# A change to a kernel

A Trainium2 kernel in raw Bass. Each change is traced through the code before it is run; then its result is given, and at the end why.

## The inputs

From the reference program:

~~~python
D_MODEL = 1024
BATCH = 1
SEQ = 1024
DEPTH = 2
N_MIXERS = 2
HEAD_DIM = 64
N_ATTN_HEADS = D_MODEL // (2 * HEAD_DIM)
ATTN_QK_DIM = 2 * N_ATTN_HEADS * HEAD_DIM
ATTN_V_DIM = N_ATTN_HEADS * 2 * HEAD_DIM
NA_HEADS = D_MODEL // HEAD_DIM
GRID_W = 64
NA_KH = 8
NA_KW = 16
D_FF = 2816
CONV_W = 3
Q_BLOCK = 128
LN_EPS = 1e-5
RMS_EPS = 1e-5
kernel_name = "hybrid_diffattn_natten_convffn_deepnorm"
_drawn_inputs = setup_inputs
def setup_inputs(seed: int = 0) -> dict:
    key = jax.random.key(seed)
    ks = jax.random.split(key, 20)
    n_a = (DEPTH + 1) // 2
    n_b = DEPTH // 2
    beta = (8.0 * DEPTH) ** -0.25
    sd = D_MODEL ** -0.5
    nrm = jax.random.normal
    x = nrm(ks[0], (BATCH, SEQ, D_MODEL), jnp.float32)
    attn_w_qk = nrm(ks[1], (n_a, D_MODEL, 2 * ATTN_QK_DIM), jnp.float32) * sd
    attn_w_v = nrm(ks[2], (n_a, D_MODEL, ATTN_V_DIM), jnp.float32) * (sd * beta)
    attn_w_qkv = jnp.concatenate([attn_w_qk, attn_w_v], axis=-1)
    attn_w_o = nrm(ks[3], (n_a, ATTN_V_DIM, D_MODEL), jnp.float32) * (ATTN_V_DIM ** -0.5 * beta)
    attn_lambda = nrm(ks[4], (n_a, 4, HEAD_DIM), jnp.float32) * 0.1
    attn_subln_g = 1.0 + 0.02 * nrm(ks[5], (n_a, 2 * HEAD_DIM), jnp.float32)
    na_dim = NA_HEADS * HEAD_DIM
    na_w_qk = nrm(ks[6], (n_b, D_MODEL, 2 * na_dim), jnp.float32) * sd
    na_w_v = nrm(ks[7], (n_b, D_MODEL, na_dim), jnp.float32) * (sd * beta)
    na_w_qkv = jnp.concatenate([na_w_qk, na_w_v], axis=-1)
    na_b_qkv = 0.01 * nrm(ks[8], (n_b, 3 * na_dim), jnp.float32)
    na_rpb = 0.05 * nrm(ks[9], (n_b, NA_HEADS, 2 * NA_KH - 1, 2 * NA_KW - 1), jnp.float32)
    na_w_o = nrm(ks[10], (n_b, na_dim, D_MODEL), jnp.float32) * (na_dim ** -0.5 * beta)
    na_b_o = 0.01 * nrm(ks[11], (n_b, D_MODEL), jnp.float32)
    ffn_w_in = nrm(ks[12], (DEPTH, D_MODEL, 2 * D_FF), jnp.float32) * (sd * beta)
    ffn_b_in = 0.01 * nrm(ks[13], (DEPTH, 2 * D_FF), jnp.float32)
    ffn_conv_w = nrm(ks[14], (DEPTH, CONV_W, 2 * D_FF), jnp.float32) * (CONV_W ** -0.5)
    ffn_conv_b = 0.01 * nrm(ks[15], (DEPTH, 2 * D_FF), jnp.float32)
    ffn_w_out = nrm(ks[16], (DEPTH, D_FF, D_MODEL), jnp.float32) * (D_FF ** -0.5 * beta)
    ffn_b_out = 0.01 * nrm(ks[17], (DEPTH, D_MODEL), jnp.float32)
    ln_g = 1.0 + 0.02 * nrm(ks[18], (DEPTH, 2, D_MODEL), jnp.float32)
    ln_b = 0.02 * nrm(ks[19], (DEPTH, 2, D_MODEL), jnp.float32)
    return {"x": x, "attn_w_qkv": attn_w_qkv, "attn_w_o": attn_w_o,
            "attn_lambda": attn_lambda, "attn_subln_g": attn_subln_g,
            "na_w_qkv": na_w_qkv, "na_b_qkv": na_b_qkv, "na_rpb": na_rpb,
            "na_w_o": na_w_o, "na_b_o": na_b_o,
            "ffn_w_in": ffn_w_in, "ffn_b_in": ffn_b_in, "ffn_conv_w": ffn_conv_w,
            "ffn_conv_b": ffn_conv_b, "ffn_w_out": ffn_w_out, "ffn_b_out": ffn_b_out,
            "ln_g": ln_g, "ln_b": ln_b}
def setup_inputs(seed=0):
    import zlib
    import numpy as np
    out = dict(_drawn_inputs(seed))
    spreads = {}
    factors = {'attn_lambda': 24.162,
     'attn_subln_g': 8.0,
     'na_b_qkv': 8.0,
     'na_rpb': 49.261,
     'na_b_o': 8.0,
     'ffn_b_in': 25.325,
     'ffn_conv_b': 26.348,
     'ffn_b_out': 5.55}
    for name, (base, spread) in spreads.items():
        noise = np.random.default_rng([zlib.crc32(name.encode()), seed]).standard_normal(out[name].shape)
        drawn = base * np.exp(spread * noise) if base else spread * noise
        out[name] = __import__('jax').numpy.asarray(drawn.astype(out[name].dtype))
    for name, factor in factors.items():
        out[name] = (out[name] * factor).astype(out[name].dtype)
    return out
~~~

## The kernel

This version passes the check below. Parts that the changes do not touch are left out, as marked.

~~~python
import math
from contextlib import ExitStack
import concourse.bass as bass
from concourse import mybir
F32 = mybir.dt.float32
F32R = mybir.dt.float32r
ALU = mybir.AluOpType
ACT = mybir.ActivationFunctionType
P = 128
# ... lines 10 to 15 stand in the diff
class Mem:
    def __init__(self, nc, ctx, prefix):
        self.nc, self.ctx, self.prefix, self.sems = nc, ctx, prefix, []
        ctx.callback(self.clear)
# ... lines 20 to 22 left out
    def sb(self, name, shape, dt=F32):
        return self.ctx.enter_context(self.nc.sbuf_tensor(f"{self.prefix}_{name}", shape, dt))
# ... lines 25 to 29 left out
    def ps(self, name, shape):
        return self.ctx.enter_context(self.nc.psum_tensor(f"{self.prefix}_{name}", shape, F32))
    def sem(self, name):
        self.sems.append(self.nc.alloc_semaphore(f"{self.prefix}_{name}"))
        return self.sems[-1]
def column_tile(w, start):
    return w.rearrange("(k p) n -> p k n", p=P)[:, :, bass.ds(start, P)]
class Prefetch:
    def __init__(self, m, wraw, tiles):
        self.wraw, self.tiles, self.done = wraw, tiles, m.sem("prefetched")
    def start(self, sp):
        for slot, src in enumerate(self.tiles):
            dst = self.wraw[:, slot]
            if len(src.shape) == 3:
                dst = dst.rearrange("p (k n) -> p k n", n=src.shape[2])
            sp.dma_start(dst, src).then_inc(self.done, 16)
# ... lines 46 to 57 stand in the diff
    def low(self, pool, k):
# ... lines 59 to 65 stand in the diff
    H = D // P
    QT = S // P
    NH = S // BANK
    QW = 2 * P
    STRIP = 2 * S - P
# ... lines 71 to 80 left out
    with ExitStack() as ctx:
        m = Mem(nc, ctx, "da")
        wraw = shared_raw[:].rearrange("p s (k n) -> p s k n", k=KT)
        prefetch = Prefetch(m, shared_raw, next_tiles)
        wh = m.sb("wh", [P, 3, KT, P], F32R)
        wl = m.sb("wl", [P, 3, KT, P], F32R)
        raw = m.sb("raw", [P, 3, S])
# ... lines 88 to 99 left out
        og = m.sb("og", [P, 2, QW])
        diag = m.sb("diag", [P, 2, P])
        ostage = m.sb("ostage", [P, 2, QW])
# ... lines 103 to 116 left out
        Sc = [m.ps(f"S{c}", [P, S]) for c in range(2)]
        tb = m.ps("tb", [P, QT, P])
# ... lines 119 to 125 stand in the diff
        ORDER = [0, 2, 4, 1, 3, 5]
        ident_zero, ident_ready = m.sem("ident_zero"), m.sem("ident_ready")
# ... lines 128 to 130 left out
        w_high, w_low = m.sem("w_high"), m.sem("w_low")
# ... lines 132 to 140 left out
        pv_done, og_ready, sq_ready, sum_done, ms_ready, rms_ready, diag_ready, spread, o_ready = (
# ... lines 142 to 144 left out
        o_stored = [m.sem(f"o_stored{i}") for i in range(2)]
# ... lines 146 to 155 left out
        def _(sp):
# ... lines 157 to 176 left out
            sp.dma_start(rows[:, :, LEFT:LEFT + rpb.shape[2]],
                         rpb.rearrange("h r c -> (h r) c").rearrange("(a p) c -> p a c", p=NR // 2)).then_inc(rows_in, 16)
            sp.dma_start(lamv[:], lam_vec.rearrange("(o a) d -> o (a d)", o=1).to_broadcast([P, 4 * DH])).then_inc(consts_in, 16)
            sp.dma_start(gsub[:, 0:1], subln_g.rearrange("(p o) -> p o", o=1)).then_inc(consts_in, 16)
            def store_table(a):
                sp.wait_ge(rows_in, 16)
                sp.dma_start(Z.rearrange("h r (g w) -> (h r) g w", w=P)[a * NR // 2:(a + 1) * NR // 2],
                             rows[:, a].unsqueeze(1).to_broadcast([NR // 2, Z.shape[2] // P, P])).then_inc(z_stored, 16)
# ... lines 185 to 191 stand in the diff
                    store(h - 1, 2)
# ... lines 193 to 202 stand in the diff
            head(0, True, True, True)
            with sp.Fori(1, H - 3) as h:
                head(h, False, True, True)
            head(H - 3, False, True, False)
            store_table(0)
            head(H - 2, False, False, False)
            store_table(1)
            sp.wait_ge(w_low, 3 * H)
            prefetch.start(sp)
            sp.wait_ge(stack_low, 4 * H)
# ... lines 213 to 224 stand in the diff
            nc.gpsimd.memset(ident[:], 0.0).then_inc(ident_zero, 1)
            pool.wait_ge(ident_zero, 1)
            nc.gpsimd.affine_select(out=ident[:], in_=ident[:], compare_op=ALU.not_equal, fill=1.0, base=0,
                                    pattern=[[-1, P]], channel_multiplier=1).then_inc(ident_ready, 1)
            nc.gpsimd.memset(rows[:], 0.0).then_inc(rows_zeroed, 1)
            nc.gpsimd.iota(strip[:], pattern=[[-1, STRIP]], base=S - P, channel_multiplier=1,
# ... lines 231 to 260 left out
            def last_head():
# ... lines 262 to 273 left out
            def head(h, first, split_next, split_last):
                for t in range(QT):
                    if t or not first:
                        scale_map(8 * h + t - 1, (t - 1) % 2)
                    if t == 0 and split_last:
                        split(h + 1, 2)
                    if split_next and t in (3, 6):
                        split(h + 2, t // 3 - 1)
                    if t % 2 == 0 and (t >= 4 or not first):
                        root(4 * h + t // 2 - 2)
                    if t == QT - 1:
                        double_k(h + 1, (scaled, 8 * h + QT - 1))
                    if t == QT - 1:
                        hold(pool, biased[1], 8 * h + QT, pool_passed)
                        nc.gpsimd.tensor_scalar(strip[:], strip[:], 0.5, 1.0, ALU.mult, ALU.mult).then_inc(strip_ready, 1)
# ... lines 289 to 301 left out
        def _(pe):
# ... lines 303 to 385 left out
            def last_head():
# ... lines 387 to 415 left out
            def head(h, first):
                done = 0
                for t in range(QT):
                    if t:
                        score(h, t)
                    if t % 2 == 0 and (t > 2 or not first):
                        square_sum(4 * h + t // 2 - 2, pb)
                    if t % 2 and (t > 3 or not first):
                        spread_rms(4 * h + t // 2 - 2, pb)
                    if t == 3:
                        turn_map(h, 1)
                    if t == 0:
                        project(h + 1, 0, 0, EARLY)
                        pe.wait_ge(kh_dup, 2 * h + 2)
                        pe.wait_ge(kl_dup, 2 * h + 2)
                        pe.wait_ge(stack_low, 4 * h + 4)
                        score(h, t)
                        project(h + 1, 0, EARLY, CHUNKS[0] - EARLY)
                    else:
                        project(h + 1, done // (3 * KT), done % (3 * KT), CHUNKS[t])
                    done += CHUNKS[t]
                    if t == 1 and not first:
                        weigh(h - 1, 3)
                    elif t in PV_STEPS and t > 1:
                        weigh(h, PV_STEPS[t])
                    if t == 2:
                        turn_v(h)
                    elif t:
                        turn_map(h, t - 1)
                    elif not first:
                        turn_map(h - 1, QT - 1)
# ... lines 447 to 473 left out
        def _(act):
# ... lines 475 to 503 left out
            def last_head():
# ... lines 505 to 520 left out
                late_map(QT - 2)
                ready.high(act, 0)
# ... lines 523 to 528 stand in the diff
                nc.scalar.activation(sq[:], pb[:, 0:QW], ACT.Square).then_inc(sq_ready, 1)
                nc.scalar.activation(og[:, q % 2], pb[:, 0:QW], ACT.Copy, scale=gsub[:, 1:2]).then_inc(og_ready, 1)
            def stacks(h, after):
# ... lines 532 to 534 left out
                for c in range(2):
                    a = slice(c * DH, (c + 1) * DH)
                    nc.scalar.activation(KH[a, c], raw[a, 1], ACT.Copy).then_inc(stack_high, 1)
                    nc.scalar.activation(QS[a, c], raw[a, 0], ACT.Copy).then_inc(stack_high, 1)
            def head(h, first):
                for t in range(QT):
                    n = 8 * h + t
                    if t in TAKE and t:
                        if TAKE[t] == 0:
                            act.wait_ge(stack_low, 4 * h + 4)
                        if TAKE[t] == 4:
                            act.wait_ge(turned, 9 * h + 2)
                        take(h + 1, TAKE[t])
                    if t == 0 and not first:
                        take(h, TAKE[0])
                    if t % 2 == 0 and (t > 2 or not first):
                        ready_o(4 * h + t // 2 - 2, t // 2)
                    if t >= 2:
                        take_map(h, t - 2)
                    elif not first:
                        take_map(h - 1, t + QT - 2)
                    if t == QT - 1:
                        stacks(h + 1, True)
                    for c in range(2):
                        if t == 2 and c == 1:
                            if not first:
                                act.wait_ge(pv_done, 4 * h)
                            take_high(9 * h + 1, Vh[:])
                        act.wait_ge(biased[c], n + 1)
                        if t >= 2:
                            act.wait_ge(turned, t_index(h, t - 2) + 1)
                        elif not first:
                            act.wait_ge(turned, t_index(h - 1, t + QT - 2) + 1)
                        nc.scalar.activation(E[:, t % 2, c], Sc[c][:], ACT.Exp, scale=-1.0, bias=mn[:, t % 2, c:c + 1],
                                             accum_out=den[:, t % 2, c:c + 1]).then_inc(exped[c], 1)
# ... lines 570 to 590 left out
        def _(dve):
            def x_low_part(t):
                dve.wait_ge(x_high, t + 1)
                at = (slice(None), slice(None), slice(t * P, (t + 1) * P))
# ... lines 595 to 602 left out
            nc.vector.tensor_scalar(gsub[:, 1:2], gsub[:, 0:1], 1.0 - lambda_init, None, ALU.mult).then_inc(g_ready, 1)
            def take_low(i, high, out):
                dve.wait_ge(t_high, i + 1)
                nc.vector.tensor_tensor(out=out, in0=tb[:], in1=high.bitcast(F32), op=ALU.subtract).then_inc(t_low, 1)
            def take_map(h, qt):
                at = (slice(None), (qt // 2) % 2, slice(None), slice((qt % 2) * P, (qt % 2 + 1) * P))
                take_low(t_index(h, qt), ATh[at], ATl[at])
            def combine(n, b):
                dve.wait_ge(scaled, n + 1)
                nc.vector.scalar_tensor_tensor(out=E[:, b, 0], in0=E[:, b, 0], scalar=rden[:, b, 0:1], in1=E[:, b, 1],
                                               op0=ALU.mult, op1=ALU.add).then_inc(combined, 1)
# ... lines 614 to 622 stand in the diff
            def stacks(h):
                for c in range(2):
                    a, b = slice(c * DH, (c + 1) * DH), slice((1 - c) * DH, (2 - c) * DH)
                    dve.wait_ge(stack_high, 4 * h + 2 * c + 1)
                    nc.vector.tensor_tensor(out=KL[a, c], in0=raw[a, 1], in1=KH[a, c].bitcast(F32),
                                            op=ALU.subtract).then_inc(stack_low, 1)
                    dve.wait_ge(stack_high, 4 * h + 2 * c + 2)
                    nc.vector.tensor_tensor(out=QS[b, c], in0=raw[a, 0], in1=QS[a, c].bitcast(F32),
                                            op=ALU.subtract).then_inc(stack_low, 1)
# ... lines 632 to 644 left out
            def late_map(n):
                at = (slice(None), (n + QT) // 2 % 2, slice(None), slice((n % 2) * P, (n % 2 + 1) * P))
                take_low(late_index(n), ATh[at], ATl[at])
            def last_head():
# ... lines 649 to 670 left out
                combine(8 * h + QT - 1, 1)
                late_map(QT - 2)
# ... lines 673 to 678 stand in the diff
            def head(h, first):
                for t in range(QT):
                    n = 8 * h + t
                    if t or not first:
                        combine(n - 1, (t - 1) % 2)
                    if t >= 2:
                        take_map(h, t - 2)
                    elif not first:
                        take_map(h - 1, t + QT - 2)
                    if t >= 5 and t % 2 == 1:
                        finish_o(h, (t - 5) // 2, pb)
                    elif t % 2 == 1 and not first:
                        finish_o(h - 1, (t + 3) // 2, pb)
                    if t == 0:
                        dve.wait_ge(strip_ready, h + 1)
                    bias_maps(n, t)
                    if t % 2 == 0 and (t >= 4 or not first):
                        mean_square(4 * h + t // 2 - 2, pb)
                    if t == 2:
                        take_low(9 * h + 1, Vh[:], Vl[:])
                    if t == QT - 1:
                        stacks(h + 1)
                    invert(n, t)
# ... lines 702 to 709 left out
class Norm:
    EPS = 1e-5
    def __init__(self, nc, m, X, g, b, XTh, XTl, ident, turned_psum, finished, gb=None):
        self.nc, self.X, self.g, self.b = nc, X, g, b
        self.XTh, self.XTl, self.ident, self.tp, self.finished = XTh, XTl, ident, turned_psum, finished
        TT, self.D = X.shape[1:]
        self.gb = m.sb("gb", [P, 2, self.D]) if gb is None else gb
        self.stats = m.sb("stats", [P, self.D // BANK, 6])
        self.mv = m.sb("mv", [P, TT, 2])
        self.ve = m.sb("ve", [P, TT])
        self.rstd = m.sb("rstd", [P, TT])
        self.power = m.sb("power", [P, 1])
        self.gb_in = m.sem("gb_in")
        self.power_set = m.sem("power_set")
        self.stats_done = m.sem("stats_done")
        self.mv_done = m.sem("mv_done")
        self.ve_done = m.sem("ve_done")
        self.rooted = m.sem("rooted")
        self.gained = m.sem("gained")
        self.scaled = m.sem("scaled")
        self.shifted, self.finished_y = m.sem("shifted"), m.sem("finished_y")
        self.turned = m.sem("turned")
        self.high_done = m.sem("high_done")
        self.low_done = m.sem("low_done")
# ... lines 734 to 782 left out
    def high(self, act, t):
        act.wait_ge(self.turned, t + 1)
        self.nc.scalar.activation(self.XTh[:, :, t * P:(t + 1) * P], self.tp[t % 2][:], ACT.Copy).then_inc(self.high_done, 1)
    def low(self, dve, t):
        dve.wait_ge(self.high_done, t + 1)
# ... lines 788 to 794 stand in the diff
        m = Mem(nc, ctx, name)
        prefetch = Prefetch(m, raw, next_tiles)
        oraw = m.sb("oraw", [P, 2, S])
        bias = m.sb("bias", [P, D])
        pg = [m.ps(f"pg{i}", [P, D]) for i in range(2)]
        tp = [m.ps(f"tp{i}", [P, KT, P]) for i in range(2)]
        FIRST = 4
        sums = [pg[0][:], pg[1][:], tp[0][:].rearrange("p k n -> p (k n)"), tp[1][:].rearrange("p k n -> p (k n)")]
        sums += [pg[t % 2][:] for t in range(FIRST, TT)]
        FINISHED = (TT - 2, TT - 1)
        norm = Norm(nc, m, X, g, b, XTh, XTl, ident, tp, FINISHED)
        w_in = [m.sem(f"w_in{i}") for i in range(2)]
# ... lines 807 to 813 stand in the diff
        NORMS = {4: [3], 5: [4], 6: [5, 6], 7: [7]}
        TURNS = {4: [0], 5: [1, 2], 6: [3, 4], 7: [5, 6, 7]}
        @block.sync
        def _(sp):
            def load_head(k):
                sp.dma_start(oraw[:, k % 2], OT[k * P:(k + 1) * P, :]).then_inc(o_in[k % 2], 16)
# ... lines 820 to 831 stand in the diff
                sp.dma_start(X[:, t], x[t * P:(t + 1) * P, :]).then_inc(x_in[t], 16)
# ... lines 833 to 835 left out
            prefetch.start(sp)
            prefetch.wait(sp)
        @block.gpsimd
# ... lines 839 to 847 stand in the diff
            if b_o is not None:
                pool.wait_ge(bias_in, 16)
                for t in range(FIRST - 1):
                    biased(t)
            pool.wait_ge(norm.gb_in, 32)
            for t in range(TT):
                norm.root(pool, t)
                if b_o is not None and t == 0:
                    biased(FIRST - 1)
# ... lines 857 to 859 left out
            prefetch.wait(pool)
# ... lines 861 to 888 stand in the diff
                    products(t, k)
# ... lines 890 to 893 left out
        @block.scalar
# ... lines 895 to 906 stand in the diff
                norm.scale(act, t)
            for t in range(FIRST, TT):
# ... lines 909 to 911 left out
                for u in TURNS[t]:
# ... lines 913 to 922 stand in the diff
                dve.wait_ge(product, t + 1)
                dve.wait_ge(x_in[t], 16)
                nc.vector.scalar_tensor_tensor(out=X[:, t], in0=X[:, t], scalar=alpha, in1=sums[t], op0=ALU.mult,
                                               op1=ALU.add).then_inc(summed, 1)
            def normed(t):
                dve.wait_ge(summed, t + 1)
                if b_o is not None:
                    if t >= FIRST:
                        if t == FIRST:
                            dve.wait_ge(bias_in, 16)
                        nc.vector.tensor_tensor(out=X[:, t], in0=X[:, t], in1=bias[:], op=ALU.add).then_inc(with_bias, 1)
# ... lines 934 to 948 left out
def ffn_stage(nc, name, w_in_d, b_in, conv_w, conv_b, w_out, b_out, g, b, x_out, X, XTh, XTl, ident, alpha, last_layer,
              wraw, WH, WL, WHf, next_tiles):
    D = w_in_d.shape[0]
    FF = w_out.shape[0]
    KT, TT, FT = D // P, X.shape[1], FF // P
    HK = KT // 2
    S = TT * P
# ... lines 956 to 958 left out
    GROUPS = FT // 2 - 2
    OUTS = TT * (D // BANK)
    LAST = GROUPS * OUTS
    SLOTS = 4
# ... lines 963 to 965 left out
    with ExitStack() as ctx:
        m = Mem(nc, ctx, name)
        prefetch = None if last_layer else Prefetch(m, wraw, next_tiles)
# ... lines 969 to 972 left out
        H = m.sb("H", [P, 2, S + 2])
# ... lines 974 to 1228 left out
            def products(out, r, f0, n, first, last_f):
                t, half = r // 2, r % 2
                for f in range(f0, f0 + n):
                    (ah, al), (wh, wl, _) = a_slot(f), d_slot(f)
                    for j, (a, w) in enumerate(((ah, wh), (ah, wl), (al, wh))):
                        last = nc.tensor.matmul(out, a[:, t * P:(t + 1) * P], w[:, half * BANK:(half + 1) * BANK],
                                                start=(f == first and j == 0), stop=(f == last_f and j == 2))
                return last
# ... lines 1237 to 1426 left out
        def _(dve):
            def mix_lower(c):
                for half in range(2):
                    dve.wait_ge(mix_high, 2 * c + half + 1)
                    at = slice(2 * half, 2 * half + 2)
                    high, low = places[c]
                    nc.vector.tensor_tensor(out=low[:, at], in0=po[:, at], in1=high[:, at].bitcast(F32),
                                            op=ALU.subtract).then_inc(mix_low, 1)
            def add(r):
                t, half = r // 2 % TT, r % 2
                at = X[:, t, half * BANK:(half + 1) * BANK]
# ... lines 1438 to 1455 left out
            def low(f):
                dve.wait_ge(a_high, f + 1)
                high, out = a_slot(f)
# ... lines 1459 to 1564 left out
            def add_last(r):
                t, half = r // 2, r % 2
                at = X[:, t, half * BANK:(half + 1) * BANK]
                dve.wait_ge(down_done, LAST + r + 1)
                nc.vector.tensor_tensor(out=at, in0=last_bank(r), in1=at, op=ALU.add).then_inc(added, 1)
            for t in range(TT):
                add_last(2 * t)
                add_last(2 * t + 1)
                dve.wait_ge(added, LAST + 2 * t + 2)
# ... lines 1574 to 1577 left out
                if t >= 4 and not last_layer:
                    norm.low(dve, t - 4)
# ... lines 1580 to 1586 stand in the diff
    H = D // P
    ROWS = S // GW
    QT = S // P
# ... lines 1590 to 1593 left out
    WIDE = KH_ * GW
    KB = WIDE // P
# ... lines 1596 to 1603 left out
    with ExitStack() as ctx:
        m = Mem(nc, ctx, "na")
        wraw = shared_raw[:].rearrange("p s (k n) -> p s k n", k=KT)
        prefetch = Prefetch(m, shared_raw, next_tiles)
        wh = m.sb("wh", [P, 3, KT, P], F32R)
        wl = m.sb("wl", [P, 3, KT, P], F32R)
        raw = m.sb("raw", [P, 3, S])
# ... lines 1611 to 1622 left out
        ostage = m.sb("ostage", [DH, 2, BANK])
# ... lines 1624 to 1634 left out
        w_high, w_low = m.sem("w_high"), m.sem("w_low")
# ... lines 1636 to 1644 left out
        qz_ready = [m.sem(f"qz_ready{c}") for c in range(2)]
        scored, biased, exped, inverted, scaled = (m.sem(x) for x in ("scored", "biased", "exped", "inverted", "scaled"))
# ... lines 1647 to 1653 stand in the diff
        def t_index(h, s):
            return TURNS * h + (s if s < 2 else s + 2)
        def v_index(h, part):
            return TURNS * h + 2 + part
        def halves(c):
            return slice(c * DH, (c + 1) * DH), slice((1 - c) * DH, (2 - c) * DH)
# ... lines 1660 to 1662 left out
        def _(sp):
# ... lines 1664 to 1673 left out
            def store(h, q):
                sp.wait_ge(o_ready, 8 * h + 2 * q + 2)
                sp.dma_start(OT[bass.ds(h * P + (q // 2) * DH, DH), (q % 2) * BANK:(q % 2 + 1) * BANK],
                             ostage[:, q % 2]).then_inc(o_stored[q % 2], 16)
# ... lines 1678 to 1683 left out
            for h in range(H):
                if h + 1 < H:
                    load(h + 1, 2)
                if h:
                    store(h - 1, 2)
                    load_table(h, 1)
# ... lines 1690 to 1701 stand in the diff
                    sp.wait_ge(stack_low[1], 2 * H)
# ... lines 1703 to 1713 stand in the diff
                pool.wait_ge(w_in[j % 2], 16 * (2 * h + j // 2) if j % 2 == 0 else 16 * h)
                pool.wait_ge(proj_done, 6 * h + 2 * j - 4)
                pool.wait_ge(w_low, 3 * h + j)
                nc.gpsimd.tensor_scalar(wh[:, j], wraw[:, j % 2], 1.0, 1.0, ALU.mult, ALU.mult).then_inc(w_high, 1)
                pool.wait_ge(w_high, 3 * h + j + 1)
                nc.gpsimd.tensor_tensor(out=wl[:, j], in0=wraw[:, j % 2], in1=wh[:, j].bitcast(F32),
                                        op=ALU.subtract).then_inc(w_low, 1)
            tables = [0]
            def table(h, c):
# ... lines 1723 to 1729 left out
                for r in range(2):
                    at = slice(r * GW, (r + 1) * GW)
# ... lines 1732 to 1753 left out
            def cross_v(h, s):
                pool.wait_ge(t_low, v_index(h, 1) + 1)
                pool.wait_ge(scaled, STEPS * h + s + 1)
                for r in range(2):
                    at, tile = slice(r * GW, (r + 1) * GW), KB * (1 - r)
# ... lines 1759 to 1767 left out
            for r in range(2):
                low, high = colmask[r * GW:(r + 1) * GW, 0:GW - KW], colmask[r * GW:(r + 1) * GW, KW:GW]
# ... lines 1770 to 1780 left out
            for h in range(H):
                for s in range(STEPS):
# ... lines 1783 to 1790 left out
                    if s == 7 and h + 1 < H:
# ... lines 1792 to 1797 stand in the diff
                        double_k(h + 1, 0, scaled, STEPS * h + s + 1)
# ... lines 1799 to 1801 left out
            for k in range(READY_HEADS):
                ready.low(pool, k)
        @block.tensor
        def _(pe):
# ... lines 1806 to 1822 left out
            def score(h, s):
# ... lines 1824 to 1839 left out
                if wraps[qt]:
                    for r in range(2):
                        q = QZ[:, c, qt - WRAP0, r]
                        at = lo + r * WIDE
# ... lines 1844 to 1854 left out
            def turn_v(h, part):
# ... lines 1856 to 1859 left out
                for k in range(KB):
                    at = (part * KB + k) * P
                    last = nc.tensor.transpose(tb[i % 2][:, k, :], raw[:, 2, at:at + P], ident[:])
                last.then_inc(turned, 1)
            def weigh(h, s):
# ... lines 1865 to 1881 left out
                if wraps[qt]:
                    for r, v in enumerate((V[:, v0, c], Vx[:, qt - WRAP0, c])):
                        at = slice(r * GW, (r + 1) * GW)
# ... lines 1885 to 1916 left out
        def _(act):
# ... lines 1918 to 1932 left out
            def high(h, s):
# ... lines 1934 to 1964 left out
            for h in range(H):
                for s in range(STEPS):
# ... lines 1967 to 1988 left out
                    if s == 3:
                        high_v(h, 0)
# ... lines 1991 to 1996 stand in the diff
                if s < 2:
                    high(*back(H, s, 2))
# ... lines 1999 to 2001 left out
        def _(dve):
            def low(h, s):
                step, i = STEPS * h + s, t_index(h, s)
                dve.wait_ge(t_high, i + 1)
                nc.vector.tensor_tensor(out=PT[:, step % 3, :, 1], in0=tb[i % 2][:],
                                        in1=PT[:, step % 3, :, 0].bitcast(F32), op=ALU.subtract).then_inc(t_low, 1)
            def low_v(h, part):
                i, at = v_index(h, part), slice(part * KB, (part + 1) * KB)
                dve.wait_ge(t_high, i + 1)
                nc.vector.tensor_tensor(out=V[:, at, :, 1], in0=tb[i % 2][:].rearrange("p k (c d) -> p k c d", c=2),
                                        in1=V[:, at, :, 0].bitcast(F32), op=ALU.subtract).then_inc(t_low, 1)
            def add_o(h, s):
                i = 8 * h + s // 2
                dve.wait_ge(o_half, i + 1)
                if i:
# ... lines 2017 to 2028 stand in the diff
                dve.wait_ge(stack_high[c], 2 * h + 2)
                nc.vector.tensor_tensor(out=QS[b, c], in0=raw[a, 0], in1=QS[a, c].bitcast(F32),
                                        op=ALU.subtract).then_inc(stack_low[c], 1)
                nc.vector.tensor_tensor(out=KL[a, c], in0=raw[a, 1], in1=KH[a, c].bitcast(F32),
                                        op=ALU.subtract).then_inc(stack_low[c], 1)
                dve.wait_ge(stack_low[c], 2 * h + 2)
                nc.vector.tensor_copy(KL[b, c], KL[a, c].bitcast(F32)).then_inc(kl_dup[c], 1)
            for j in range(3):
                dve.wait_ge(w_high, j + 1)
# ... lines 2038 to 2071 left out
def build(nc, x, attn_w_qkv, attn_w_o, attn_lambda, attn_subln_g, na_w_qkv, na_b_qkv, na_rpb, na_w_o, na_b_o,
          ffn_w_in, ffn_b_in, ffn_conv_w, ffn_conv_b, ffn_w_out, ffn_b_out, ln_g, ln_b, out):
    _, S, D = x.shape
    GW, KROWS, KCOLS = 64, 8, 16
    depth = ffn_w_in.shape[0]
    alpha = (2.0 * depth) ** 0.25
    lambda_init = 0.8 - 0.6
    x_dram, out_dram = x[0], out[0]
    OT = nc.dram_tensor("heads_t", [D, S], F32, kind="Internal").ap()
    x1 = nc.dram_tensor("x_mid", [S, D], F32, kind="Internal").ap()
    Z = nc.dram_tensor("rpb_rows", [na_rpb.shape[1], na_rpb.shape[2], GW * P], F32, kind="Internal").ap()
# ... lines 2083 to 2106 stand in the diff
_INS = ["x", "attn_w_qkv", "attn_w_o", "attn_lambda", "attn_subln_g", "na_w_qkv", "na_b_qkv", "na_rpb", "na_w_o",
        "na_b_o", "ffn_w_in", "ffn_b_in", "ffn_conv_w", "ffn_conv_b", "ffn_w_out", "ffn_b_out", "ln_g", "ln_b"]
# ... lines 2109 to 2122 left out
~~~

## The check

Each version is built for the chip and then run in the instruction-level simulator with its race detector on. The run must end, and the outputs must be finite and agree with the reference within bounds. A version can fail by a data race, a semaphore race, a deadlock, NaN or inf, wrong values, a read of memory that it has not written, or a refusal by the build. The simulator fills memory that was never written with NaN and refuses most reads of bytes that still belong to an earlier tile.

## Change 1, to the kernel above

~~~diff
--- before.py
+++ after.py
@@ -10,6 +10,8 @@
 BANK = 512
 LEFT = 48
 READY_HEADS = 2
+WEIGHT_SLOT = 5
+TAIL_SLOT = 6
 def hold(eng, sem, value, passed):
     eng.wait_ge(sem, value)
     eng.sem_inc(passed, 1)
@@ -46,12 +48,21 @@
     def wait(self, eng):
         eng.wait_ge(self.done, 16 * len(self.tiles))
 class FirstHeads:
-    def __init__(self, nc, m, raw, OT, XTh, XTl, tiles):
+    def __init__(self, nc, m, raw, OT, XTh, XTl, tiles, weights, prefetch):
+        self.weights, self.prefetch = weights, prefetch
+        self.weight_rounded, self.weight_split = m.sem("weight_rounded"), m.sem("weight_split")
         self.nc, self.raw, self.OT, self.XTh, self.XTl, self.tiles = nc, raw, OT, XTh, XTl, tiles
         self.heads_in, self.heads_high, self.heads_low = m.sem("heads_in"), m.sem("heads_high"), m.sem("heads_low")
     def load(self, sp):
         for k in range(self.tiles):
             sp.dma_start(self.raw[:, k], self.OT[k * P:(k + 1) * P, :]).then_inc(self.heads_in, 16)
+    def weight_high(self, act):
+        self.prefetch.wait(act)
+        self.nc.scalar.activation(self.XTh[:, WEIGHT_SLOT], self.weights, ACT.Copy).then_inc(self.weight_rounded, 1)
+    def weight_low(self, eng, engine):
+        eng.wait_ge(self.weight_rounded, 1)
+        engine.tensor_tensor(out=self.XTl[:, WEIGHT_SLOT], in0=self.weights, in1=self.XTh[:, WEIGHT_SLOT].bitcast(F32),
+                             op=ALU.subtract).then_inc(self.weight_split, 1)
     def high(self, act, k):
         act.wait_ge(self.heads_in, 16 * self.tiles)
         self.nc.scalar.activation(self.XTh[:, k], self.raw[:, k], ACT.Copy).then_inc(self.heads_high, 1)
@@ -59,7 +70,7 @@
         pool.wait_ge(self.heads_high, k + 1)
         self.nc.gpsimd.tensor_tensor(out=self.XTl[:, k], in0=self.raw[:, k], in1=self.XTh[:, k].bitcast(F32),
                                      op=ALU.subtract).then_inc(self.heads_low, 1)
-def diff_attention_stage(nc, x, w_qkv, lam_vec, subln_g, rpb, Z, OT, XTh, XTl, ident, S, lambda_init, shared_raw, next_tiles):
+def diff_attention_stage(nc, x, w_qkv, lam_vec, subln_g, rpb, Z, OT, XTh, XTl, ident, S, lambda_init, shared_raw, next_tiles, tail):
     D = w_qkv.shape[0]
     KT = D // P
     DH = 64
@@ -119,7 +130,7 @@
         pa = m.ps("pa", [P, BANK])
         pb = m.ps("pb", [P, BANK])
         LAST = H - 1
-        ready = FirstHeads(nc, m, raw, OT, XTh, XTl, READY_HEADS)
+        ready = FirstHeads(nc, m, raw, OT, XTh, XTl, READY_HEADS, shared_raw[:, 0], prefetch)
         late_v = [x[:, KT - 1].rearrange("p (k n) -> p k n", n=P) for x in (XTh, XTl)]
         places = [c[:].rearrange("p (k n) -> p k n", n=P) for c in Sc] + [tb[:]]
         xp = [places[t % 3] for t in range(QT)]
@@ -185,7 +196,7 @@
             def store(h, q):
                 sp.wait_ge(o_ready, 4 * h + q + 1)
                 sp.dma_start(OT[bass.ds(h * P, P), q * QW:(q + 1) * QW], ostage[:, q % 2]).then_inc(o_stored[q % 2], 16)
-            def head(h, first, load_two_on, load_three_on):
+            def head(h, first, load_two_on, load_three_on, last=False):
                 if load_two_on:
                     load(h + 2, 0)
                 if not first:
@@ -193,10 +204,12 @@
                     store(h - 1, 3)
                 if load_two_on:
                     load(h + 2, 2)
-                store(h, 0)
+                if not last:
+                    store(h, 0)
                 if load_three_on:
                     load(h + 3, 1)
-                store(h, 1)
+                if not last:
+                    store(h, 1)
             for j in range(3):
                 load(1, j)
             load(2, 1)
@@ -213,12 +226,10 @@
             for b in range(2):
                 sp.wait_ge(o_stored[b], 16 * 2 * READY_HEADS)
             ready.load(sp)
-            head(H - 1, False, False, False)
-            store(H - 1, 2)
-            store(H - 1, 3)
+            head(H - 1, False, False, False, last=True)
             prefetch.wait(sp)
             for b in range(2):
-                sp.wait_ge(o_stored[b], 16 * 2 * H)
+                sp.wait_ge(o_stored[b], 16 * 2 * (H - 1))
             sp.wait_ge(z_stored, 32)
         @block.gpsimd
         def _(pool):
@@ -523,6 +534,7 @@
                 late_o(o + 2)
                 late_map(QT - 1)
                 ready.high(act, 1)
+                ready.weight_high(act)
                 late_o(o + 3)
             def ready_o(i, q):
                 act.wait_ge(pv_done, i + 1)
@@ -614,9 +626,11 @@
             def finish_o(h, q, out):
                 i = 4 * h + q
                 dve.wait_ge(spread, i + 1)
-                if not (isinstance(i, int) and i < 2):
+                to_tail = isinstance(h, int) and h == LAST
+                if not to_tail and not (isinstance(i, int) and i < 2):
                     dve.wait_ge(o_stored[q % 2], 16 * (2 * h + q // 2))
-                nc.vector.tensor_tensor(out=ostage[:, q % 2], in0=out[:, QW:2 * QW], in1=og[:, q % 2], op=ALU.mult).then_inc(o_ready, 1)
+                place = tail[:, q * QW:(q + 1) * QW] if to_tail else ostage[:, q % 2]
+                nc.vector.tensor_tensor(out=place, in0=out[:, QW:2 * QW], in1=og[:, q % 2], op=ALU.mult).then_inc(o_ready, 1)
             def mean_square(i, out):
                 dve.wait_ge(sum_done, i + 1)
                 nc.vector.tensor_scalar(ms[:], out[:, QW:QW + 2], 1.0 / P, RMS_EPS, ALU.mult, ALU.add).then_inc(ms_ready, 1)
@@ -673,6 +687,7 @@
                 finish_o(h, 1, late_bank(o + 1))
                 mean_square(o + 2, late_bank(o + 2))
                 late_map(QT - 1)
+                ready.weight_low(dve, nc.vector)
                 finish_o(h, 2, late_bank(o + 2))
                 mean_square(o + 3, late_bank(o + 3))
                 finish_o(h, 3, late_bank(o + 3))
@@ -788,7 +803,7 @@
         at = (slice(None), slice(None), slice(t * P, (t + 1) * P))
         self.nc.vector.tensor_tensor(out=self.XTl[at], in0=self.tp[t % 2][:], in1=self.XTh[at].bitcast(F32),
                                      op=ALU.subtract).then_inc(self.low_done, 1)
-def output_stage(nc, name, OT, w_o, b_o, x, g, b, X, XTh, XTl, ident, alpha, raw, wh, wl, next_tiles):
+def output_stage(nc, name, OT, w_o, b_o, x, g, b, X, XTh, XTl, ident, alpha, raw, wh, wl, next_tiles, tail):
     S, D = x.shape
     KT, TT = D // P, S // P
     with ExitStack() as ctx:
@@ -807,7 +822,8 @@
         o_in = [m.sem(f"o_in{i}") for i in range(2)]
         x_in = [m.sem(f"x_in{t}") for t in range(TT)]
         bias_in = m.sem("bias_in")
-        first_low = m.sem("first_low")
+        first_used, first_copied = m.sem("first_used"), m.sem("first_copied")
+        tail_high, tail_low = m.sem("tail_high"), m.sem("tail_low")
         w_high, w_low, o_high, o_low = m.sem("w_high"), m.sem("w_low"), m.sem("o_high"), m.sem("o_low")
         product, summed, with_bias = (m.sem(s) for s in ("product", "summed", "with_bias"))
         block = ctx.enter_context(nc.Block())
@@ -820,12 +836,10 @@
             for k in range(READY_HEADS, READY_HEADS + 2):
                 load_head(k)
             for k in range(2, KT):
-                if k == 2:
-                    sp.wait_ge(first_low, 1)
-                else:
+                if k > 2:
                     sp.wait_ge(w_low, k - 2)
                 sp.dma_start(raw[:, k % 2], w_o[k * P:(k + 1) * P, :]).then_inc(w_in[k % 2], 16)
-                if k >= READY_HEADS + 2:
+                if READY_HEADS + 2 <= k < KT - 1:
                     sp.wait_ge(o_low, k - READY_HEADS - 1)
                     load_head(k)
             for t in range(TT):
@@ -839,9 +853,12 @@
         def _(pool):
             norm.set_power(pool)
             for k in range(1, KT):
-                pool.wait_ge(w_high, k + 1)
+                pool.wait_ge(w_high, k)
                 nc.gpsimd.tensor_tensor(out=wl[:, k], in0=raw[:, k % 2], in1=wh[:, k].bitcast(F32),
                                         op=ALU.subtract).then_inc(w_low, 1)
+                if k == 2:
+                    nc.gpsimd.tensor_scalar(wl[:, 0], XTl[:, WEIGHT_SLOT].bitcast(F32), 1.0, 1.0, ALU.mult,
+                                            ALU.mult).then_inc(first_copied, 1)
             def biased(t):
                 pool.wait_ge(summed, t + 1)
                 nc.gpsimd.tensor_tensor(out=X[:, t], in0=X[:, t], in1=bias[:], op=ALU.add).then_inc(with_bias, 1)
@@ -861,28 +878,33 @@
             for k in range(2):
                 at = KT - 2 + k
                 nc.gpsimd.tensor_scalar(wh[:, at], raw[:, k], 1.0, 1.0, ALU.mult, ALU.mult).then_inc(w_high, 1)
-                pool.wait_ge(w_high, KT + k + 1)
+                pool.wait_ge(w_high, KT + k)
                 nc.gpsimd.tensor_tensor(out=wl[:, at], in0=raw[:, k], in1=wh[:, at].bitcast(F32),
                                         op=ALU.subtract).then_inc(w_low, 1)
         @block.tensor
         def _(pe):
             def products(t, k):
-                for n, (o, w) in enumerate(((XTh, wh), (XTh, wl), (XTl, wh))):
+                high, low = (XTh[:, WEIGHT_SLOT], XTl[:, WEIGHT_SLOT]) if k == 0 and t < FIRST else (wh[:, k], wl[:, k])
+                for n, (o, w) in enumerate(((XTh, high), (XTh, low), (XTl, high))):
                     for half in range(D // BANK):
                         last = nc.tensor.matmul(sums[t][:, half * BANK:(half + 1) * BANK],
-                                                o[:, k, t * P:(t + 1) * P], w[:, k, half * BANK:(half + 1) * BANK],
+                                                o[:, k, t * P:(t + 1) * P], w[:, half * BANK:(half + 1) * BANK],
                                                 start=(k == 0 and n == 0), stop=(k == KT - 1 and n == 2))
                 if k == KT - 1:
                     last.then_inc(product, 1)
+                return last
             for k in range(KT):
-                if k == 0:
-                    pe.wait_ge(first_low, 1)
-                else:
+                if k:
                     pe.wait_ge(w_low, k)
-                if k >= READY_HEADS:
+                if k == KT - 1:
+                    pe.wait_ge(tail_low, 1)
+                elif k >= READY_HEADS:
                     pe.wait_ge(o_low, k - READY_HEADS + 1)
                 for t in range(FIRST):
-                    products(t, k)
+                    last = products(t, k)
+                if k == 0:
+                    last.then_inc(first_used, 1)
+            pe.wait_ge(first_copied, 2)
             for t in range(FIRST, TT):
                 pe.wait_ge(summed, t - FIRST + 1 if t < FIRST + 2 else t - 1)
                 for k in range(KT):
@@ -895,12 +917,18 @@
         def _(act):
             if b_o is not None:
                 act.dma_start(bias[:], b_o.rearrange("(o d) -> o d", o=1).to_broadcast([P, D])).then_inc(bias_in, 16)
-            for k in range(KT):
+            for k in range(1, KT):
                 if k >= 2:
                     act.wait_ge(w_in[k % 2], 16 * (k // 2))
                 nc.scalar.activation(wh[:, k], raw[:, k % 2], ACT.Copy).then_inc(w_high, 1)
-                if k < READY_HEADS:
+                if k == 1:
+                    nc.scalar.activation(XTh[:, KT - 1], tail[:], ACT.Copy).then_inc(tail_high, 1)
+                    nc.scalar.activation(wh[:, 0], XTh[:, WEIGHT_SLOT].bitcast(F32), ACT.Copy).then_inc(first_copied, 1)
+                if k < READY_HEADS or k == KT - 1:
                     continue
+                if k == WEIGHT_SLOT:
+                    act.wait_ge(first_used, 1)
+                    act.wait_ge(first_copied, 2)
                 act.wait_ge(o_in[k % 2], 16 * ((k - READY_HEADS) // 2 + 1))
                 nc.scalar.activation(XTh[:, k], oraw[:, k % 2], ACT.Copy).then_inc(o_high, 1)
             for t in range(3):
@@ -913,10 +941,13 @@
                     norm.high(act, u)
         @block.vector
         def _(dve):
-            dve.wait_ge(w_high, 1)
-            nc.vector.tensor_tensor(out=wl[:, 0], in0=raw[:, 0], in1=wh[:, 0].bitcast(F32), op=ALU.subtract).then_inc(first_low, 1)
-            for k in range(READY_HEADS, KT):
+            dve.wait_ge(tail_high, 1)
+            nc.vector.tensor_tensor(out=XTl[:, KT - 1], in0=tail[:], in1=XTh[:, KT - 1].bitcast(F32),
+                                    op=ALU.subtract).then_inc(tail_low, 1)
+            for k in range(READY_HEADS, KT - 1):
                 dve.wait_ge(o_high, k - READY_HEADS + 1)
+                if k == TAIL_SLOT:
+                    dve.wait_ge(tail_low, 1)
                 nc.vector.tensor_tensor(out=XTl[:, k], in0=oraw[:, k % 2], in1=XTh[:, k].bitcast(F32),
                                         op=ALU.subtract).then_inc(o_low, 1)
             def add(t):
@@ -1580,7 +1611,7 @@
             if not last_layer:
                 for t in range(TT - 4, TT):
                     norm.low(dve, t)
-def neighbourhood_stage(nc, w_qkv, b_qkv, Z, OT, XTh, XTl, ident, S, GW, KH_, KW, shared_raw, next_tiles):
+def neighbourhood_stage(nc, w_qkv, b_qkv, Z, OT, XTh, XTl, ident, S, GW, KH_, KW, shared_raw, next_tiles, tail):
     D = w_qkv.shape[0]
     KT = D // P
     DH = 64
@@ -1647,7 +1678,7 @@
         turned, t_high, t_low, vx_ready = m.sem("turned"), m.sem("t_high"), m.sem("t_low"), m.sem("vx_ready")
         pv_done, o_half, o_out, o_ready = (m.sem(x) for x in ("pv_done", "o_half", "o_out", "o_ready"))
         o_stored = [m.sem(f"o_stored{i}") for i in range(2)]
-        ready = FirstHeads(nc, m, raw, OT, XTh, XTl, READY_HEADS)
+        ready = FirstHeads(nc, m, raw, OT, XTh, XTl, READY_HEADS, shared_raw[:, 0], prefetch)
         block = ctx.enter_context(nc.Block())
         def bank(h, j):
             return pb[0] if h == 0 and j % 2 else pa
@@ -1690,12 +1721,13 @@
                     store(h - 1, 3)
                 if h + 2 < H:
                     load(h + 2, 0)
-                store(h, 0)
                 if h + 1 < H:
+                    store(h, 0)
                     load_table(h + 1, 0)
                 if h + 2 < H:
                     load(h + 2, 1)
-                store(h, 1)
+                if h + 1 < H:
+                    store(h, 1)
                 if h + 2 == H:
                     sp.wait_ge(w_low, 3 * H)
                     prefetch.start(sp)
@@ -1703,11 +1735,9 @@
                     for i in range(2):
                         sp.wait_ge(o_stored[i], 16 * 2 * READY_HEADS)
                     ready.load(sp)
-            store(H - 1, 2)
-            store(H - 1, 3)
             prefetch.wait(sp)
             for i in range(2):
-                sp.wait_ge(o_stored[i], 16 * 2 * H)
+                sp.wait_ge(o_stored[i], 16 * 2 * (H - 1))
         @block.gpsimd
         def _(pool):
             def split(h, j):
@@ -1792,6 +1822,8 @@
                         split(h + 1, 2)
                     if s == 10 and h + 2 < H:
                         split(h + 2, 0)
+                    if s == 10 and h + 1 == H:
+                        ready.weight_low(pool, nc.gpsimd)
                     if s == 12 and h + 1 < H:
                         table(h + 1, 0)
                     if s == 13 and h + 1 < H:
@@ -1991,6 +2023,8 @@
                         high_v(h, 1)
                     if s == 11 and h + 1 < H:
                         stacks(h + 1, 0)
+                    if s == 9 and h + 1 == H:
+                        ready.weight_high(act)
                     if h + 1 == H and s >= STEPS - 2 * READY_HEADS and s % 2:
                         ready.high(act, (s - STEPS) // 2 + READY_HEADS)
             for s in range(4):
@@ -2017,12 +2051,14 @@
                     dve.wait_ge(o_ready, i)
                 nc.vector.tensor_tensor(out=osum[:].rearrange("p t a q -> p (t a q)"), in0=pb[i % 2][0:DH, :], in1=otmp[:],
                                         op=ALU.add).then_inc(o_out, 1)
-                if s % 4 == 1 and i >= 4:
-                    q = s // 4
+                q, at = s // 4, (s // 2 % 2) * 2 * P
+                if s % 4 == 1 and i >= 4 and h + 1 < H:
                     dve.wait_ge(o_stored[q % 2], 16 * (2 * h + q // 2))
                 dve.wait_ge(o_out, i + 1)
-                at = (s // 2 % 2) * 2 * P
-                nc.vector.tensor_tensor(out=ostage[:, (s // 4) % 2, at:at + 2 * P].rearrange("p (t q) -> p t q", t=2),
+                place = ostage[:, q % 2, at:at + 2 * P]
+                if h + 1 == H:
+                    place = tail[(q // 2) * DH:(q // 2 + 1) * DH, (q % 2) * BANK + at:(q % 2) * BANK + at + 2 * P]
+                nc.vector.tensor_tensor(out=place.rearrange("p (t q) -> p t q", t=2),
                                         in0=osum[:, :, 0], in1=osum[:, :, 1], op=ALU.add).then_inc(o_ready, 1)
             def stacks(h, c):
                 a, b = halves(c)
@@ -2083,24 +2119,25 @@
     with ExitStack() as ctx:
         XTh = ctx.enter_context(nc.sbuf_tensor("XTh", [P, D // P, S], F32R))
         XTl = ctx.enter_context(nc.sbuf_tensor("XTl", [P, D // P, S], F32R))
+        tail = nc.alloc_sbuf_tensor_at("last_head", [P, S], F32, offset=nc.sbuf_base - 4 * S * (D // P - TAIL_SLOT))
         raw = ctx.enter_context(nc.sbuf_tensor("raw_weights", [P, 2, D], F32))
         ident = ctx.enter_context(nc.sbuf_tensor("ident", [P, P], F32))
         first_rows = [[w[0][k * P:(k + 1) * P, :] for k in range(2)] for w in (attn_w_o, na_w_o)]
         first_up = [[column_tile(w, gate * ffn_w_out.shape[1]) for gate in range(2)] for w in (ffn_w_in[0], ffn_w_in[1])]
         first_qk = [column_tile(na_w_qkv[0], j * D) for j in range(2)]
         diff_attention_stage(nc, x_dram, attn_w_qkv[0], attn_lambda[0], attn_subln_g[0], na_rpb[0], Z, OT, XTh, XTl,
-                             ident, S, lambda_init, raw, first_rows[0])
+                             ident, S, lambda_init, raw, first_rows[0], tail)
         for i in range(depth):
             if i == 1:
                 neighbourhood_stage(nc, na_w_qkv[0], na_b_qkv[0], Z, OT, XTh, XTl, ident, S, GW, KROWS, KCOLS, raw,
-                                    first_rows[1])
+                                    first_rows[1], tail)
             with ExitStack() as layer:
                 X = layer.enter_context(nc.sbuf_tensor(f"X{i}", [P, S // P, D], F32))
                 WH = layer.enter_context(nc.sbuf_tensor(f"WH{i}", [P, D // P, D], F32R))
                 WHf = nc.alloc_sbuf_tensor_at(f"WHf{i}", [P, D // P, D], F32, offset=nc.sbuf_base - 4 * D // P * D)
                 WL = layer.enter_context(nc.sbuf_tensor(f"WL{i}", [P, D // P, D], F32R))
                 output_stage(nc, f"wo{i}", OT, (attn_w_o, na_w_o)[i][0], (None, na_b_o[0])[i], (x_dram, x1)[i],
-                             ln_g[i, 0], ln_b[i, 0], X, XTh, XTl, ident, alpha, raw, WH, WL, first_up[i])
+                             ln_g[i, 0], ln_b[i, 0], X, XTh, XTl, ident, alpha, raw, WH, WL, first_up[i], tail)
                 ffn_stage(nc, f"ff{i}", ffn_w_in[i], ffn_b_in[i], ffn_conv_w[i], ffn_conv_b[i], ffn_w_out[i], ffn_b_out[i],
                           ln_g[i, 1], ln_b[i, 1], (x1, out_dram)[i], X, XTh, XTl, ident, alpha, i == depth - 1, raw, WH,
                           WL, WHf, first_qk)
~~~

### Trace

1. Hunks in order.
- Constants: `WEIGHT_SLOT = 5`, `TAIL_SLOT = 6`.
- `FirstHeads`: two new semaphores; `weight_high` writes `XTh[:, 5]`; `weight_low` writes `XTl[:, 5]`; both read `shared_raw[:, 0]`.
- Attention `sp`: the last head's four stores go; the final wait becomes `16 * 2 * (H - 1)`.
- Attention `act` and `dve`: the weight split enters `last_head`; `finish_o` writes `tail` for `LAST`.
- Output stage: `first_low` goes; `first_used`, `first_copied`, `tail_high`, `tail_low` arrive; `w_high` has one increment fewer; head 7 comes from `tail`; weight row 0 comes from slot 5.
- Neighbourhood: the same store removal, a split on `act` and `pool`, and `add_o` to `tail`.
- `build`: `tail` is placed inside `XTl`.

2. Where is `tail`? `nc.sbuf_base - 4 * S * (D // P - TAIL_SLOT)` is the base minus 8192 bytes, taken right after `XTl`. A slot of `XTl` is 4096 bytes, so `tail` is exactly `XTl[:, 6]`. The size is [128, 1024] F32, one slot. `WHf` subtracts a whole 32768 bytes in the same position after its tensor, so the arithmetic has the same base. No space is added.

3. Attention, last head's writes. Are projections still reading slots 5 and 6? `project(h + 1, ...)` is called in `head(h)`, so head H-1 is projected during head H-2. `finish_o` begins `dve.wait_ge(spread, i + 1)`; `spread` is a PE increment from the last head, issued after those matmuls. The Trainium skill's TensorE page says matmuls start and complete in program order, so `tail` is safe. For `XTh[:, 5]`, `weight_high` follows `ready.high(act, 1)` and `late_o(o + 2)`; the latter's body starts from the last head's PV results in `ready_o`'s pattern, `pv_done`. The body of `late_o` itself is left out. `late_map(QT - 1)` also consumes last-head transposes. `late_v` takes slot 7 only, and the ready heads slots 0 and 1: disjoint from 5 and 6.

4. Could `prefetch.wait(act)` hang? `sp` runs `head(H - 2, ...)`, `store_table(1)`, waits `w_low` 3H, then `prefetch.start(sp)`. None of these needs `last_head` work. DVE waits `weight_rounded` 1 after `late_map(QT - 1)` and `mean_square(o + 2)`; ACT sets it after its own `late_o(o + 2)`, `late_map(QT - 1)` and two `ready.high`. ACT's `og[:, q % 2]` reuse for q=2 and q=3 depends on `finish_o` 0 and 1, both issued on DVE before the new wait. No cycle is seen. DVE reads `shared_raw[:, 0]` after ACT, which waited for the full prefetch count.

5. Store counts. Each head adds two 16s to each `o_stored`. With H = 8, heads 0..6 give 32 * 7 = 224 = `16 * 2 * (H - 1)`. `head(H - 1, ..., last=True)` still issues `store(h - 1, 2)` and 3. In `finish_o`, `to_tail` skips the `o_stored` wait, right since `ostage` is untouched; for `h - 1 == H - 2` the wait stays. A loop register `h` fails `isinstance`, so it takes the old path. `last_head`'s binding of `h` is in left-out lines; its calls `finish_o(h, 1..3)` imply head 7.

6. Neighbourhood. `add_o` for h=7: s=1 gives q=0, `at`=0, rows 0:64, columns 0:256; s=3 gives columns 256:512; s=5 columns 512:768; s=15 gives q=3, `at`=256, rows 64:128, columns 768:1024. This matches `store`'s row `(q // 2) * DH` and column `(q % 2) * BANK`. Inputs at partition 0 with output at 64 have the shape of `KL[b, c]` from `KL[a, c]`, a start at a quadrant. Both inputs are `osum` on partitions 0:64, so no pair of differing input quadrants arises.

7. Are slots 5 and 6 free there? `o_half` for head 7 comes after PE work of head 7, behind its own projections since its scores and PV results need them; PE order closes `tail`. `weight_high` at s=9 follows `high_v(h, 0)` at s=3, which consumes a transpose of `raw[:, 2]`, the projected V. So all projections precede it. `weight_low` on `pool` at s=10 waits `weight_rounded`. `double_k` there waits `scaled` of step s, so `pool` trails ACT's exponentials and does not gate ACT's step 9 from step 10. The prefetch starts at h=6 once `w_low` is 24. Stores 0..6 again total 224 per semaphore.

8. Output stage, first trips. PE k=0 waits for nothing: `XTh[:, 0]`, `XTl[:, 0]` and slot 5 were written in the preceding stage's block. The block boundary itself is in unseen code, and ready heads already crossed it. The matmul slice `high[:, half * BANK:...]` is [128, 512] F32R; legal shape.
ACT k=1: `wh[1]`, `w_high`=1; `XTh[7] = tail`; `wh[0] = XTh[5]`, `first_copied`+1. ACT k=2 waits `w_in[0]` 16, `w_high`=2.
Pool k=1 waits `w_high` 1, k=2 waits 2, k=7 waits 7: matches seven increments. The two late pool splits wait 8 and 9, after their own increments.

9. `sp` k=2 now loads `raw[:, 0]` without a wait. Does anyone still read `raw[:, 0]`? Row 0 is read nowhere in this stage: ACT begins at k=1, PE uses slot 5. The previous readers were in the earlier block. k=3 waits `w_low` 1, after `wl[1]`. Closed.

10. Slot 5 reuse. ACT k=5 waits `first_used` 1 and `first_copied` 2 before writing `XTh[:, 5]`. `first_used` rides on the last matmul of `products(3, 0)`, and earlier ones complete before it. `first_copied` has increments from ACT and pool, but 2 needs both, so the total is unambiguous. DVE writes `XTl[:, 5]` only after `o_high` 4, set by that ACT copy. PE as data reads slot 5 at k=5 after `o_low` 4. Pool's copy needs only `w_high` 2, so ACT's wait is met.

11. Slot 6 and head 7. DVE waits `tail_high`, reads `tail`, writes `XTl[:, 7]`. At k=6 it waits `tail_low` 1 before overwriting slot 6; ACT's read of `tail` is behind `tail_high`. PE k=7 waits `w_low` 7 and `tail_low` 1; k=6 waits `o_low` 5, and k=2..6 give five. Heads loaded are 2..6: `sp` waits `o_low` 1, 2, 3 at k=4, 5, 6, each freeing the right `oraw` half. `sp` k=7 waits only `w_low` 5; pool reaches it because ACT increments `w_high` at k=5 before its new waits.

12. Later tiles. PE waits `first_copied` 2 before t=4, then uses `wh[:, 0]` and `wl[:, 0]`, copies of already split values. `norm.high` and `norm.low` overwrite slots after PE work that is behind that wait. `w_low` still totals 7 before the late splits, so left-out `w_low` waits are unaffected; whether some left-out line waits on `w_high` is not visible.

13. Weighing: every new access found has an order. The riskiest is `XTh[:, 5]`/`XTl[:, 5]` holding a weight and then head 5, closed by `act.wait_ge(first_used, 1)` and `act.wait_ge(first_copied, 2)`. Second is `tail` within `XTl`, closed by `dve.wait_ge(tail_low, 1)`. The residue is unseen lines in `last_head` and the stage boundary. The forecast is a pass.

Verdict before the run: it passes the check (chance of passing: 86 in 100).

### Result

The version passed the check. It also gave the right result on a Trainium2 chip.

## Why change 1 passed

A near version deadlocked:

~~~text
DeadlockException: Deadlock detected!
simulate(): machine quiescent with 8 timeline(s) still parked — deadlock:
  Core 0: PL waits for an instruction of its own.
  The program has branches, so an instruction said to be still to come may never run.
  Core 0: PL is stuck at I-3241 (TensorTensor, kernel.py:882): wo0_w_high (Sem131) is 8 and must be >= 9. PL I-3242 (TensorScalarPtr, kernel.py:880) would add 1, but comes 1 instruction after this wait, on the same engine.
[cut]
~~~

From that version to this one:

~~~diff
--- before.py
+++ after.py
@@ -879,5 +879,5 @@
                 at = KT - 2 + k
                 nc.gpsimd.tensor_scalar(wh[:, at], raw[:, k], 1.0, 1.0, ALU.mult, ALU.mult).then_inc(w_high, 1)
-                pool.wait_ge(w_high, KT + k + 1)
+                pool.wait_ge(w_high, KT + k)
                 nc.gpsimd.tensor_tensor(out=wl[:, at], in0=raw[:, k], in1=wh[:, at].bitcast(F32),
                                         op=ALU.subtract).then_inc(w_low, 1)
~~~

The change starts ACT's weight loop at `range(1, KT)`, so ACT raises `w_high` seven times where it used to raise it eight. Every wait on that semaphore that counted row 0 has to drop by one. Pool's early wait became `pool.wait_ge(w_high, k)`, reaching 7 at k=7.

In the late loop Pool issues its own `then_inc(w_high, 1)` and then waits `KT + k`: 7+1=8 for k=0, and 9 for k=1. Both are reachable, and each still orders the subtraction after the copy that wrote `wh[:, at]`.

The near version kept `KT + k + 1`. At k=0 it wants 9 with the semaphore at 8. The message says exactly this: `wo0_w_high` is 8 and must be at least 9, and the `TensorScalarPtr` that would add 1 comes one instruction later on the same engine. The rule comes from the code's counts and from the message: a wait must be met by increments issued before it or by another engine.

The other delicate place is slot 5, which holds a weight and then head 5. `act.wait_ge(first_used, 1)` and `act.wait_ge(first_copied, 2)` keep the overwrite behind the matmuls and both copies.

The trace in hindsight. The forecast was right. Step 8 decided it: seven ACT increments, then Pool waits of 8 and 9 behind Pool's own increments, which is the line that separates this version from the near one. No count in it is false, but one sentence of step 7 is: it says that `double_k` at s=10 makes `pool` trail ACT's exponentials, yet that call stands under `if s == 13 and h + 1 < H:` and does not run in head 7, so it orders nothing there.

Step 7 is thin: `high_v(h, 0)` consumes part 0, four tiles or 512 of 1024 columns of V, and the step names only that half; the hunk prints `high_v(h, 1)` directly after `high_v(h, 0)` in the `s == 3` branch, which consumes the second half too, though the body of `high_v` is left out. Step 3 guesses at the body of `late_o`; step 8 leans on the unseen stage boundary; step 12 leaves other `w_high` waits open. The pass settles these doubts for the simulator, and the chip run gave the right result.

To carry over. When a change moves one item out of a loop that counts a semaphore, recount every wait on that semaphore, including a later loop on another engine that adds its own increment before it waits.
